# Rescheduling of the deferred MLP row-norm work between the output-projection loop and the first feed-forward loop

A Trainium2 kernel in Tile, reviewed for correctness before it was run.

## The reference

~~~python
import math
import jax, jax.numpy as jnp
from jax import lax
import numpy as np
D_MODEL = 1024
BATCH = 1
SEQ = 2048
DEPTH = 1
D_MIX = D_MODEL
GLA_WIDTH = D_MIX // 2
GLA_HEADS = 4
GLA_DK = GLA_WIDTH // 2 // GLA_HEADS
GLA_DV = GLA_WIDTH // GLA_HEADS
GLA_RANK = 16
GLA_TAU = 16.0
GLA_CHUNK = 64
DSA_WIDTH = D_MIX - GLA_WIDTH
DSA_HEADS = 8
DSA_DH = DSA_WIDTH // DSA_HEADS
DSA_PATTERN = ((128, 1), (512, 4), (2048, 16))
DSA_BLOCK = 128
REL_BUCKETS = 32
REL_MAX_DIST = 2048
D_FF = 4 * D_MODEL
EPS = 1e-6
NEG = -1e30
IN_SPLITS = (
    GLA_HEADS * GLA_DK,
    GLA_HEADS * GLA_DK,
    GLA_WIDTH,
    GLA_WIDTH,
    GLA_RANK,
    DSA_WIDTH,
    DSA_WIDTH,
    DSA_WIDTH,
)
D_IN = sum(IN_SPLITS)
kernel_name = "hymba_gla_dilated_swa_block"
def rmsnorm(x, g):
    xf = x.astype(jnp.float32)
    y = xf * lax.rsqrt(jnp.mean(xf * xf, axis=-1, keepdims=True) + EPS)
    return (y * g.astype(jnp.float32)).astype(x.dtype)
def t5_bucket(dist):
    max_exact = REL_BUCKETS // 2
    n = np.maximum(dist, 0)
    large = max_exact + (np.log(np.maximum(n, 1) / max_exact)
                         / math.log(REL_MAX_DIST / max_exact)
                         * (REL_BUCKETS - max_exact)).astype(np.int32)
    large = np.minimum(large, REL_BUCKETS - 1)
    return np.where(n < max_exact, n, large).astype(np.int32)
def gla_mixer(q, k, v, glog):
    B, S, H, dk = q.shape
    dv = v.shape[-1]
    C = GLA_CHUNK
    n = S // C
    f32 = jnp.float32
    q = (q.astype(f32) * dk ** -0.5).reshape(B, n, C, H, dk)
    k = k.astype(f32).reshape(B, n, C, H, dk)
    v = v.astype(f32).reshape(B, n, C, H, dv)
    b = jnp.cumsum(glog.astype(f32).reshape(B, n, C, H, dk), axis=2)
    b_last = b[:, :, -1]
    q_dec = q * jnp.exp(b)
    k_inv = k * jnp.exp(-b)
    k_end = k * jnp.exp(b_last[:, :, None] - b)
    causal = jnp.tril(jnp.ones((C, C), dtype=bool))
    att = jnp.einsum('bnihk,bnjhk->bnhij', q_dec, k_inv)
    att = jnp.where(causal, att, 0.0)
    o_intra = jnp.einsum('bnhij,bnjhv->bnihv', att, v)
    inc = jnp.einsum('bnjhk,bnjhv->bnhkv', k_end, v)
    def step(state, inp):
        decay, upd = inp
        return decay[..., None] * state + upd, state
    _, s_prev = lax.scan(step, jnp.zeros((B, H, dk, dv), f32),
                         (jnp.exp(b_last).swapaxes(0, 1), inc.swapaxes(0, 1)))
    s_prev = s_prev.swapaxes(0, 1)
    o_inter = jnp.einsum('bnihk,bnhkv->bnihv', q_dec, s_prev)
    return (o_intra + o_inter).reshape(B, S, H, dv)
def dilated_branch(q, k, v, rel_bias, window, dilation):
    B, S, H, Dh = q.shape
    L = DSA_BLOCK
    span = window // dilation
    unit = dilation * L
    Sp = -(-S // unit) * unit
    n = Sp // dilation
    nb = n // L
    f32 = jnp.float32
    def to_sub(t):
        t = jnp.pad(t, ((0, 0), (0, Sp - S), (0, 0), (0, 0)))
        return t.reshape(B, n, dilation, H, Dh).transpose(0, 2, 3, 1, 4)
    def band(t):
        tb = jnp.pad(t, ((0, 0), (0, 0), (0, 0), (L, 0), (0, 0))).reshape(B, dilation, H, nb + 1, L, Dh)
        return jnp.concatenate([tb[:, :, :, :-1], tb[:, :, :, 1:]], axis=4)
    qb = to_sub(q).reshape(B, dilation, H, nb, L, Dh)
    kb = band(to_sub(k))
    vb = band(to_sub(v))
    steps = L + np.arange(L)[:, None] - np.arange(2 * L)[None, :]
    in_band = (steps >= 0) & (steps <= span)
    key_idx = np.arange(nb)[:, None, None] * L + np.arange(2 * L)[None, None, :] - L
    mask = jnp.asarray(in_band[None] & (key_idx >= 0))
    bias = jnp.transpose(rel_bias[t5_bucket(steps * dilation)], (2, 0, 1)).astype(f32)
    s = jnp.einsum('bdhcqe,bdhcke->bdhcqk', qb, kb).astype(f32) + bias[:, None]
    s = jnp.where(mask, s, NEG)
    m = jnp.max(s, axis=-1, keepdims=True)
    p = jnp.exp(s - m)
    den = jnp.sum(p, axis=-1, keepdims=True)
    o = jnp.einsum('bdhcqk,bdhcke->bdhcqe', p, vb.astype(f32)) / den
    lse = (m + jnp.log(den))[..., 0]
    o = o.reshape(B, dilation, H, n, Dh).transpose(0, 3, 1, 2, 4).reshape(B, Sp, H, Dh)[:, :S]
    lse = lse.reshape(B, dilation, H, n).transpose(0, 3, 1, 2).reshape(B, Sp, H)[:, :S]
    return o, lse
def dilated_mixer(q, k, v, rel_bias):
    q = q * DSA_DH ** -0.5
    outs, lses = [], []
    for window, dilation in DSA_PATTERN:
        o, lse = dilated_branch(q, k, v, rel_bias, window, dilation)
        outs.append(o)
        lses.append(lse)
    w = jax.nn.softmax(jnp.stack(lses, axis=0), axis=0)
    return jnp.sum(w[..., None] * jnp.stack(outs, axis=0), axis=0)
def setup_inputs(seed: int = 0) -> dict:
    key = jax.random.key(seed)
    ks = jax.random.split(key, 16)
    f32 = jnp.float32
    nrm = lambda k, shape, scale: jax.random.normal(k, shape, f32) * scale
    return {
        "x": jax.random.normal(ks[0], (BATCH, SEQ, D_MODEL), f32),
        "attn_norm_g": 1.0 + nrm(ks[1], (DEPTH, D_MODEL), 0.02),
        "w_in": nrm(ks[2], (DEPTH, D_MODEL, D_IN), D_MODEL ** -0.5),
        "gla_gate_w2": nrm(ks[3], (DEPTH, GLA_RANK, GLA_HEADS * GLA_DK), GLA_RANK ** -0.5),
        "gla_gate_b": nrm(ks[4], (DEPTH, GLA_HEADS * GLA_DK), 0.1),
        "gla_norm_g": 1.0 + nrm(ks[5], (DEPTH, GLA_WIDTH), 0.02),
        "rel_bias": nrm(ks[6], (REL_BUCKETS, DSA_HEADS), 0.1),
        "w_out": nrm(ks[7], (DEPTH, D_MIX, D_MODEL), D_MIX ** -0.5),
        "mlp_norm_g": 1.0 + nrm(ks[8], (DEPTH, D_MODEL), 0.02),
        "w_ff1": nrm(ks[9], (DEPTH, D_MODEL, D_FF), D_MODEL ** -0.5),
        "w_ff2": nrm(ks[10], (DEPTH, D_FF, D_MODEL), D_FF ** -0.5),
        "final_norm_g": 1.0 + nrm(ks[11], (D_MODEL,), 0.02),
    }
def reference(x, attn_norm_g, w_in, gla_gate_w2, gla_gate_b, gla_norm_g, rel_bias,
              w_out, mlp_norm_g, w_ff1, w_ff2, final_norm_g):
    B, S, _ = x.shape
    split_at = [int(i) for i in np.cumsum(IN_SPLITS)[:-1]]
    h = x
    for l in range(DEPTH):
        nx = rmsnorm(h, attn_norm_g[l])
        proj = jnp.einsum('bsd,dp->bsp', nx, w_in[l])
        gq, gk, gv, gr, glow, dq, dk_, dv_ = jnp.split(proj, split_at, axis=-1)
        gate_pre = (jnp.einsum('bsr,rk->bsk', glow, gla_gate_w2[l]) + gla_gate_b[l]).astype(jnp.float32)
        glog = jax.nn.log_sigmoid(gate_pre) / GLA_TAU
        o_a = gla_mixer(gq.reshape(B, S, GLA_HEADS, GLA_DK),
                        gk.reshape(B, S, GLA_HEADS, GLA_DK),
                        gv.reshape(B, S, GLA_HEADS, GLA_DV),
                        glog.reshape(B, S, GLA_HEADS, GLA_DK))
        o_a = o_a * lax.rsqrt(jnp.mean(o_a * o_a, axis=-1, keepdims=True) + EPS)
        o_a = o_a * gla_norm_g[l].astype(jnp.float32).reshape(GLA_HEADS, GLA_DV)
        o_a = o_a.reshape(B, S, GLA_WIDTH) * jax.nn.silu(gr.astype(jnp.float32))
        o_b = dilated_mixer(dq.reshape(B, S, DSA_HEADS, DSA_DH),
                            dk_.reshape(B, S, DSA_HEADS, DSA_DH),
                            dv_.reshape(B, S, DSA_HEADS, DSA_DH),
                            rel_bias).reshape(B, S, DSA_WIDTH)
        mixed = jnp.concatenate([o_a, o_b], axis=-1).astype(h.dtype)
        h = h + jnp.einsum('bsm,md->bsd', mixed, w_out[l])
        nm = rmsnorm(h, mlp_norm_g[l])
        a = jnp.square(jax.nn.relu(jnp.einsum('bsd,df->bsf', nm, w_ff1[l])))
        h = h + jnp.einsum('bsf,fd->bsd', a, w_ff2[l])
    return rmsnorm(h, final_norm_g)
_drawn_inputs = setup_inputs
def setup_inputs(seed=0):
    import zlib
    import numpy as np
    out = dict(_drawn_inputs(seed))
    spreads = {}
    factors = {'attn_norm_g': 2.97,
     'gla_gate_b': 3.05,
     'gla_norm_g': 6.558,
     'rel_bias': 6.869,
     'mlp_norm_g': 10.689,
     'final_norm_g': 7.989}
    for name, (base, spread) in spreads.items():
        noise = np.random.default_rng([zlib.crc32(name.encode()), seed]).standard_normal(out[name].shape)
        drawn = base * np.exp(spread * noise) if base else spread * noise
        out[name] = __import__('jax').numpy.asarray(drawn.astype(out[name].dtype))
    for name, factor in factors.items():
        out[name] = (out[name] * factor).astype(out[name].dtype)
    return out
~~~

## The kernel before

This version passed the check below.

Parts that the change does not touch are left out, as marked.

~~~python
import math
from contextlib import ExitStack
import numpy as np
import concourse.bass as bass
import concourse.tile as tile
from concourse import mybir
from concourse.masks import make_identity
F32 = mybir.dt.float32
FR = mybir.dt.float32r
I32 = mybir.dt.int32
AF = mybir.ActivationFunctionType
OP = mybir.AluOpType
AX = mybir.AxisListType
S = 2048
D = 1024
NT = S // 128
HT = NT // 2
CH = D // 128
FF = 4096
EPS = 1e-6
BIG = 3e38
NEG = 1e30
GQ, GK, GV, GR, DQ, DK, DV = 0, 256, 512, 1024, 1552, 2064, 2576
DIL = (1, 4, 16)
SLOT = 2112
AHEAD, LAG = 3, 2
OTHER = [7, 9, 10, 11, 12, 13] + [14 * k + n for k in (1, 2, 3) for n in (0, 8, 10, 11, 12, 13)]
G0, GE = 8, 56
BANKS = {"a": 2, "c": 3, "d": 2, "o": 1}
SUMS = """14 = a00 + a02
# ... lines 31 to 57 left out
SUMS = [line.split() for line in SUMS.splitlines()]
EARLY, LATE = 5, 12
SINGLE = {0: "a10", 1: "a13", 2: "a32", 22: "a01"}
PRODUCTS = """1 . =00 +01 | +11
# ... lines 62 to 91 left out
PRODUCTS = [_product(line) for line in PRODUCTS.splitlines()]
NPH = len(PRODUCTS)
RESIDUAL = {(0, 1): 5, (3, 0): 6, (0, 0): 7, (1, 0): 8, (3, 1): 9, (2, 1): 10, (1, 1): 11, (2, 0): 14}
MADE = [int(w[0]) for w in SUMS if w[0][0] != "t"]
AT = {p: i for i, p in enumerate(MADE + list(SINGLE))}
def emit(tc, a, stop=99):
    nc = tc.nc
    V, A, G, T, SP = nc.vector, nc.scalar, nc.gpsimd, nc.tensor, nc.sync
    es = ExitStack()
    const = es.enter_context(tc.tile_pool(name="const", bufs=1))
    up = es.enter_context(tc.tile_pool(name="up", bufs=1))
    psum = es.enter_context(tc.tile_pool(name="psum", bufs=1, space=bass.MemoryType.PSUM))
    dram = es.enter_context(tc.tile_pool(name="dram", bufs=1, space=bass.MemoryType.DRAM))
    def ps(tag):
        return psum.tile([128, 512], F32, name="ps_" + tag, tag=tag, bufs=BANKS[tag])
    def slot(name, dt=F32, n=SLOT):
        return up.tile([128, SLOT], dt, name=name, tag="u", bufs=25)[:, :n]
# ... lines 109 to 122 left out
    ident = const.tile([128, 128], F32, name="ident")
    make_identity(nc, ident)
    perm = const.tile([128, 128], F32, name="perm")
# ... lines 126 to 128 left out
    pair = const.tile([128, 2], F32, name="pair")
# ... lines 130 to 132 left out
    stats = const.tile([128, 48], F32, name="stats")
# ... lines 134 to 170 left out
    gqD = dram.tile([2, 128, S], F32, name="gqD")
    gkD = dram.tile([2, 128, S], F32, name="gkD")
    gvD = dram.tile([S, 512], F32, name="gvD")
    srD = dram.tile([S, 512], F32, name="srD")
    glD = dram.tile([S, 256], F32, name="glD")
    qD = [dram.tile([128, 2, S], F32, name=f"qD{p}") for p in range(4)]
    kD = [dram.tile([128, 2, S], F32, name=f"kD{p}") for p in range(4)]
    vD = dram.tile([S, 512], F32, name="vD")
    vN = dram.tile([S, 512], F32, name="vN")
    boD = [[dram.tile([S, 132], F32, name=f"boD{p}_{b}") for b in range(2)] for p in range(4)]
    mixD = dram.tile([S, D], F32, name="mixD")
    hD = dram.tile([S, D], F32, name="hD")
    hTD = dram.tile([2, 7, 4, 128, 512], F32, name="hTD")
    actD = dram.tile([NPH, 128, 8, 2, 256], F32, name="actD")
    rowD = dram.tile([8, 3, 384], F32, name="rowD")
    rbD = [dram.tile([8, 128, 384], F32, name=f"rbD{d}") for d in range(3)]
# ... lines 187 to 191 left out
    small = const.tile([128, 96], F32, name="small")
    lows = [misc[:, 2 * D:2 * D + 50], small[:, :50].bitcast(FR)]
    GP = 1056
# ... lines 195 to 203 left out
    NG = len(groups)
# ... lines 205 to 215 left out
    TF = {j: [slot(f"tb{j}", FR) for _ in range(2 if j < 7 else 1)] for j in order}
    xt = slot("xt")
    TF[7].append(slot("wcomb", FR))
    TB = {j: [view(t, (4, 512)) for t in TF[j]] for j in order}
    xs = [t[:, D * q:D * q + D] for t in (xp, bp) for q in range(2)] + [c22[:, :D], last[:, :D]]
    xs += [xt[:, D * q:D * q + D] for q in range(2)]
    gD, wD = dram.tile([1, D], F32, name="gD"), dram.tile([17, 256], F32, name="wD")
    nTD = dram.tile([7, 4, 128, 512], F32, name="nTD")
# ... lines 224 to 268 left out
    FREE = {}
# ... lines 270 to 346 left out
    def block(n, k, t):
# ... lines 348 to 351 left out
        B = TB[((1, 2), (4, 3))[t // 4][k]]
        W = view(first_w[n][k], (2, 4, 256))
# ... lines 354 to 361 left out
    def product(at, i):
# ... lines 363 to 370 left out
        B, W = TB[j], comb(at, w)
# ... lines 372 to 458 left out
    X = {}
# ... lines 460 to 702 left out
    wsD = {j: dram.tile([2, 128, 2, 2, 512], F32, name=f"wsD{j}") for j in (1, 12)}
# ... lines 704 to 818 left out
    class Unit:
# ... lines 820 to 822 left out
        def scores(self):
# ... lines 824 to 826 left out
            O = self.b.O
# ... lines 828 to 887 left out
    def combine_load(pr, half):
        ts, u = slice(8 * half, 8 * half + 8), slot("cmb")
        R = [view(u[:, 1056 * b:], (8, 132)) for b in range(2)]
# ... lines 891 to 893 left out
    def combine(pr, t0, n, loaded, X):
        ts = slice(t0, t0 + n)
        R = [outs[pr, 0][:, ts], *[r[:, t0 % 8:t0 % 8 + n] for r in loaded]]
        at = (small if t0 < 8 else gst["small"])[:, t0 // 4 % 2 * 48 if n == 4 else 0:]
        E, Z, M = view(at, (3, n, 2)), view(at[:, 6 * n:], (2, n, 2)), view(at[:, 10 * n:], (n, 2))
        nm = [r[:, :, 130:132] for r in R]
        den = [r[:, :, 0:130:129] for r in R]
        W = X if pr == 3 else G
# ... lines 902 to 1051 left out
    WO, WB = {}, {}
# ... lines 1053 to 1072 left out
    wtD = dram.tile([4, 128, 2 * D], F32, name="wtD")
# ... lines 1074 to 1163 left out
    NU = len(units)
# ... lines 1165 to 1270 left out
    def mix_block(p, e, q, tag):
        t = tiles[2 * p + e]
        pv = view(ps(tag), (4, 128))
        for k in range(4):
            of = mxs[p][:, e, (4 * q + k) * 128:(4 * q + k + 1) * 128]
            T.transpose(pv[:, k], outs[3, 0][:, t, 1:129] if t < 8 and 4 * q + k == 7 else of, ident)
        return pv
    w1 = a["w_ff1"].rearrange("o (c p) n -> p (o c) n", p=128)
    NP = FF // 256
    order = (1, 2, 6, 5, 7, 3, 4)
    apart = [(g, j) for g in range(2) for j in order]
    mixed = [(0, 1), (0, 2), (0, 6), (1, 1), (0, 5), (1, 2), (0, 7), (1, 6), (0, 3), (1, 5), (0, 4), (1, 7), (1, 3), (1, 4)]
    jobs1 = [(g + n, j) for g in range(0, 2 * NP, 2) for n, j in (mixed if g in (0, NP - 2, NP) else apart)]
    raw1, acc1 = [], []
    def load_w1(g, halves=(0, 1)):
        if g < 2 * NP:
            if len(raw1) < 2:
                raw1.append(view(slot("w1raw"), (CH, 256)))
            g0 = g % NP * 256
            for k in halves:
                G.dma_start(raw1[g % 2][:, 4 * k:4 * k + 4], w1[:, 4 * k:4 * k + 4, g0:g0 + 256])
    def prep1(at):
        if at >= len(jobs1):
            return
        g, j = jobs1[at]
        r = raw1[g % 2]
        (a11, a12), (a21, a22) = [[r[:, 4 * k:4 * k + 4, n * 128:n * 128 + 128] for k in range(2)] for n in range(2)]
        c = combs0[at % 4]
        split(c[:, 0], c[:, 1], {1: a11, 2: a12, 6: a11, 5: a21, 7: a11, 3: a12, 4: a22}[j])
        if j == 2:
            V.tensor_tensor(a21, a21, a22, op=OP.add)
            V.tensor_tensor(a11, a21, a11, op=OP.subtract)
            V.tensor_tensor(a12, a12, a11, op=OP.subtract)
        if j == 6:
            V.tensor_tensor(a11, a22, a11, op=OP.subtract)
        if j in (7, 4):
            load_w1(g + 2, (0,) if j == 7 else (1,))
    tags = list("acdcadco")
    def bank():
        tags.append(tags.pop(0))
        return ps(tags[-1])
    xs1, ring1, even, odd, sums1, banks = [], [], [], [], [], {}
    def act_block(name, cs):
        i, k = int(name[1]), int(name[2])
        t, lo = divmod(i, 2)
        return cs[k % 2][:, 2 * (k // 2) + t, 256 * lo:256 * lo + 256]
    def act_sums(half, q, cs, which):
        if not ring1:
            ring1.extend([view(slot("ring1"), (8, 256)), view(xs1[0][:, 1024:], (4, 256))])
        outs_, temps = ring1
        for name, _, x, op, y in which:
            at = MADE.index(int(name)) if name[0] != "t" else None
            value = lambda v: (act_block(v, cs) if v[0] == "a" else temps[:, int(v[1])] if v[0] == "t"
                               else outs_[:, MADE.index(int(v)) % 8])
            dst = temps[:, int(name[1])] if at is None else outs_[:, at % 8]
            V.tensor_tensor(dst, value(x), value(y), op=OP.add if op == "+" else OP.subtract)
            if at is not None and at % 2:
                SP.dma_start(actD[at - 1:at + 1, :, q, half].rearrange("r p s -> p r s"), outs_[:, at % 8 - 1:at % 8 + 1])
            yield
    def product1(at):
        g, j = jobs1[at]
        half, gh = divmod(g, NP)
        q, par = divmod(gh, 2)
        if not xs1:
            xs1.append(slot("xs1"))
        cs = even if par == 0 else odd
        if len(cs) < (2, 1)[par]:
            cs.append(view(slot("acc1"), (4, 512)))
        C4 = cs[q % len(cs)]
        X = xs1[0][:, 512 * par:512 * par + 512]
        c11, c12, c21, c22 = [C4[:, n] for n in range(4)]
        both = (even[q % len(even)], C4)
        if j in (1, 2, 5):
            banks[par, j] = bank()
        p = banks[par, {6: 1, 7: 1, 4: 1, 3: 5}.get(j, j)]
        B, W = TB[j], combs0[at % 4]
        for c in range(4):
            mm3(p, W[:, 0, c], W[:, 1, c], B[0][:, c], B[1][:, c], c == 0 and j in (1, 2, 5), c == 3,
                skip_group_check=True)
        def square(v):
            A.activation(v, v, AF.Relu)
            A.activation(v, v, AF.Square)
        def single(n):
            for r, name in SINGLE.items():
                if int(name[2]) % 2 == par and 2 * (int(name[2]) // 2) + int(name[1]) // 2 == n:
                    SP.dma_start(actD[AT[r], :, q, half], act_block(name, both))
        if j in (1, 6, 5):
            A.activation(c22 if j == 5 else X, p, AF.Copy)
        elif j == 2:
            V.tensor_tensor(c11, p, X, op=OP.add)
            square(c11)
            single(0)
        elif j == 7:
            V.tensor_tensor(c22, p, c22, op=OP.add)
            square(c22)
            single(3)
        elif j == 3:
            V.tensor_tensor(c12, p, X, op=OP.add)
            square(c12)
            single(1)
            if par:
                sums1.append(act_sums(half, q, both, SUMS[EARLY:LATE]))
        else:
            A.activation(c21, p, AF.Relu)
            A.activation(c21, c21, AF.Square)
            single(2)
            sums1.append(act_sums(half, q, both, SUMS[LATE:] if par else SUMS[:EARLY]))
    def some_sums(n=3):
        for _ in range(n):
            while sums1 and next(sums1[0], 0) == 0:
                sums1.pop(0)
    order = (1, 2, 6, 5, 7, 3, 4)
    combs0, raw0, held0 = [], [], {}
    def raw_block(p, e, q):
        if p < 8:
            if not raw0:
                raw0.append(view(slot("ar"), (4, 4, 128)))
            A.activation(raw0[0][:, 2 * e + q], mix_block(p, e, q, "c"), AF.Copy)
    def prep0(g):
        if g >= 56:
            return
        if not combs0:
            combs0.extend(view(c[:, 1024 * q:], (2, 4, 128)) for c in [slot("mcomb", FR) for _ in range(2)]
                          for q in range(2))
        a11, a12, a21, a22 = [raw0[0][:, n] for n in range(4)]
        j, c = order[g % 7], combs0[g % 4]
        split(c[:, 0], c[:, 1], {1: a11, 2: a12, 6: a11, 5: a21, 7: a11, 3: a12, 4: a22}[j])
        if j == 2:
            V.tensor_tensor(a21, a21, a22, op=OP.add)
            V.tensor_tensor(a11, a21, a11, op=OP.subtract)
            V.tensor_tensor(a12, a12, a11, op=OP.subtract)
        if j == 6:
            V.tensor_tensor(a11, a22, a11, op=OP.subtract)
    def row_done(p, e):
        t = tiles[2 * p + e]
        SP.dma_start(hD[t * 128:t * 128 + 128], xhs[p][:, e])
        norms.append((norm_row, xhs[p][:, e], t))
        if e:
            norms.append((norm_sums, t, xhs[p]))
    def next_norm():
        if norms:
            f, *args = norms.pop(0)
            f(*args)
    def product0(g):
        p, j = g // 7, order[g % 7]
        if j in (1, 2, 5):
            held0[j] = ps({1: "a", 2: "o", 5: "d"}[j])
        b = held0[{6: 1, 7: 1, 4: 1, 3: 5}.get(j, j)]
        c = combs0[g % 4]
        for k in range(4):
            mm3(b, c[:, 0, k], c[:, 1, k], *wo_part(j, k), k == 0 and j in (1, 2, 5), k == 3, skip_group_check=True)
        e, n = {1: (0, 0), 2: (0, 0), 6: (0, 1), 3: (0, 1), 5: (1, 1), 7: (1, 1), 4: (1, 0)}[j]
        x = xhs[p][:, e, 512 * n:512 * n + 512]
        V.tensor_tensor(x, b, x, op=OP.add)
        if j in (3, 4):
            row_done(p, j == 4)
    def plain_rows(p, e):
        m = view(slot("mT", FR), (2, CH, 128))
        for q in range(2):
            split(*[m[:, i, 4 * q:4 * q + 4] for i in range(2)], mix_block(p, e, q, "c"))
        return m
    load_mix(0)
    nxt = plain_rows(0, 0)
    for at in range(4):
        p, e = divmod(at, 2)
        m = nxt
        if at == 0:
            load_x(0, True)
            tc.keep_in_program_order(SP.dma_start(gM, bcast_row(a["mlp_norm_g"], D)))
        if at in (0, 2):
            nxt = plain_rows(p, 1)
            load_mix(p + 1)
            load_x(p + 1)
        if at == 1:
            nxt = plain_rows(1, 0)
        mix_wo(at)
        if at == 3:
            for n in range(4):
                raw_block(2, n % 2, n // 2)
            load_mix(3)
            for g in range(14, 16):
                prep0(g)
        b = [ps("ad"[e]), ps("ad"[e])]
        parts_ = 2 if at < 2 else 1
        for q in range(parts_):
            for n in range(2):
                for c in range(q * CH // parts_, (q + 1) * CH // parts_):
                    mm3(b[n], m[:, 0, c], m[:, 1, c], *wo_part(((1, 12), (2, 3))[c // 4][n], c % 4), c == 0, c == CH - 1)
                if q == parts_ - 1:
                    x = xhs[p][:, e, 512 * n:512 * n + 512]
                    V.tensor_tensor(x, b[n], x, op=OP.add)
        next_norm()
        row_done(p, e)
        if at == 3:
            prep0(16)
    half0, half1 = token_pieces(0, -6, 110), token_pieces(1, 7 * (NP - 2) + 3, 130)
    for g in range(14, 56):
        p, i = divmod(g, 7)
        prep0(g + 3)
        product0(g)
        if i in (0, 1, 5):
            next_norm()
        if i == 2:
            load_x(p + 1)
            raw_block(p + 1, 0, 0)
            raw_block(p + 1, 1, 0)
        if i == 3:
            raw_block(p + 1, 0, 1)
        if i == 4:
            raw_block(p + 1, 1, 1)
            load_mix(p + 2)
        half0(g - 56)
        if g in (49, 53):
            load_w1(int(g > 49))
        if g >= 54:
            prep1(g - 54)
    w2 = a["w_ff2"].rearrange("o (c p) n -> p (o c) n", p=128)
    out2 = a["out"].rearrange("o s d -> (o s) d")
    raw_a, comb_a, raw_b, comb_b, state, fin = [], [], [], [], [], {}
    LAST = 4 * NPH
    def load_a(n, by=SP):
        if n < 2 * NPH:
            p, k = divmod(n, 2)
            if len(raw_a) < 2:
                raw_a.append(view(slot("ra"), (4, 512)))
            by.dma_start(raw_a[n % 2], actD[AT[p], :, 4 * k:4 * k + 4].rearrange("p q h s -> p q (h s)"))
    def prep_a(n):
        if n >= LAST:
            return
        if len(comb_a) < 3:
            comb_a.append(view(slot("ca", FR), (2, 2, 512)))
        c, r = comb_a[n % 3], raw_a[n // 2 % 2][:, n % 2 * 2:n % 2 * 2 + 2]
        if PRODUCTS[n // 4][0] > 0:
            split(c[:, 0], c[:, 1], r)
        else:
            A.activation(c[:, 0], r, AF.Copy, scale=-1.0)
            V.scalar_tensor_tensor(c[:, 1], r, -1.0, c[:, 0].bitcast(F32), op0=OP.mult, op1=OP.subtract)
        if n % 2:
            wanted.append(n // 2 + 2)
    fetched, wanted = {}, []
    def w2_part(n, k, m):
        first = 8 * (n % 4) + 2 * (k % 2) + k // 2
        return w2[:, first:first + 5:4, 512 * m:512 * m + 512]
    def state_of(n):
        if len(state) < 2:
            state.extend(view(slot("bs"), (4, 512)) for _ in range(2))
        return state[n % 4 // 2][:, n % 2 * 2:n % 2 * 2 + 2]
    def fetch_b(n):
        if n >= LAST:
            return
        if not raw_b:
            raw_b.extend(view(v[:, 1024 * e:], (2, 512)) for v in [slot("rb2") for _ in range(2)] for e in range(2))
        fetched[n] = []
        for op, k, m in PRODUCTS[n // 4][2]:
            if op != "=":
                v = raw_b[turns[0] % 4]
                turns[0] += 1
                (SP if n < 4 else G).dma_start(v, w2_part(n, k, m))
                fetched[n].append((op, v))
    def update_b(n, engines=None):
        if n >= LAST:
            return
        v = state_of(n)
        for op, k, m in PRODUCTS[n // 4][2]:
            if op == "=":
                SP.dma_start(v, w2_part(n, k, m))
        sums = fetched.pop(n)
        for e, (op, r) in enumerate(sums):
            (engines or ((G,), (V, V))[len(sums) - 1])[e].tensor_tensor(v, v, r, op=OP.add if op == "+" else OP.subtract)
    def prep_b(n):
        if n >= LAST:
            return
        if len(comb_b) < 3:
            comb_b.append(view(slot("cb", FR), (2, 2, 512)))
        v = comb_b[n % 3]
        split(v[:, 0], v[:, 1], state_of(n))
    def output(C, row, i, late=None, last=False):
        scr = fin["scr"][:, 512 * (i % 2):512 * (i % 2) + 512]
        ss, part = stat(2), stat()
        first, other = (0, 1) if late is None else (1 - late, late)
        gs = [fin["g"][:, 512 * n:512 * n + 512] for n in range(2)]
        def early():
            A.activation(scr, C[first], AF.Square, accum_out=ss[:, 0:1])
            if late is not None and i != 2:
                G.tensor_tensor(C[first], C[first], gs[first], op=OP.mult)
            A.activation(part, ss[:, 0:1], AF.Copy, bias=EPS, scale=1.0 / D)
        def rest():
            A.activation(scr, C[other], AF.Square, accum_out=ss[:, 1:2])
            r = rstd_of(ss[:, 1:2], D, bias=part)
            V.scalar_tensor_tensor(C[other], C[other], r, gs[other], op0=OP.mult, op1=OP.mult)
            if late is not None and i != 2:
                A.activation(C[first], C[first], AF.Copy, scale=r)
            else:
                V.scalar_tensor_tensor(C[first], C[first], r, gs[first], op0=OP.mult, op1=OP.mult)
            for n in (other, first):
                (A if last and n == first else SP).dma_start(out2[row:row + 128, 512 * n:512 * n + 512], C[n])
        early()
        return rest
    h6 = hD.rearrange("(h t s m p) n -> t s p h m n", h=2, t=2, s=2, m=2)
    acc2, done_at = {}, {}
    for n, (_, _, _, targets) in enumerate(PRODUCTS):
        for _, k, m in targets:
            done_at[k] = n
    began = {}
    for n, (_, _, _, targets) in enumerate(PRODUCTS):
        for _, k, m in targets:
            began.setdefault((k, m), n)
    def begin(ph):
        if "g" not in fin and ph >= 2:
            v = slot("gf")
            fin["g"], fin["scr"] = v[:, :D], v[:, D:2 * D]
            SP.dma_start(fin["g"], bcast_row(a["final_norm_g"], D))
        for (k, m), n in RESIDUAL.items():
            if n == ph:
                for h in range(2):
                    G.dma_start(acc2[k, m][:, 2 * h:2 * h + 2],
                                h6[k // 2, k % 2, :, h, :, 512 * m:512 * m + 512], accum_op=OP.add)
    def taken(ph, i, p):
        done = [k for k, n in done_at.items() if ph == (n if n > NPH - 4 else n + 1)]
        late = {k: m for _, k, m in PRODUCTS[ph][3] if k in done} if ph == NPH - 1 else {}
        half, block = divmod(i, 2)
        def out_of(k):
            return output([acc2[k, n][:, i] for n in range(2)], 1024 * half + 256 * k + 128 * block, i, late.get(k),
                          ph == NPH - 1 and i == 3)
        rests = [out_of(k) for k in done if k in late]
        for op, k, m in PRODUCTS[ph][3]:
            if began[k, m] == ph:
                if i == 0:
                    acc2[k, m] = view(slot("sum"), (4, 512))
                A.activation(acc2[k, m][:, i], p, AF.Copy, scale=1.0 if op == "+" else -1.0)
                continue
            v = acc2[k, m][:, i]
            V.tensor_tensor(v, v, p, op=OP.add if op == "+" else OP.subtract)
        rests.extend(out_of(k) for k in done if k not in late)
        for rest in rests:
            rest()
    def mm2(p, n, c, i, first):
        l, r = comb_a[n % 3], comb_b[n % 3]
        tk = slice(i * 128, i * 128 + 128)
        mm3(p, l[:, 0, c, tk], l[:, 1, c, tk], r[:, 0, c], r[:, 1, c], first and n % 4 == 0 and c == 0,
            n % 4 == 3 and c == 1, skip_group_check=True)
    for at in range(len(jobs1)):
        prep1(at + 2)
        some_sums(4 if jobs1[at][0] // 2 in (NP // 2 - 1, NP // 2) and at % 14 < 5 else 3)
        product1(at)
        if at in (1, 2, 4):
            next_norm()
        half0(at)
        half1(at)
        n = at + 6 - len(jobs1)
        if n == 0:
            load_a(0)
        if 0 <= n < 4:
            fetch_b(n)
            update_b(n, (V, V))
        if n == 3:
            load_a(1)
        if n in (3, 5):
            prep_b(n // 2 - 1)
            prep_a(n // 2 - 1)
            fetch_b(n // 2 + 3)
    some_sums(99)
    held2 = [None, None]
    left = None
    for ph, (_, chained, _, _) in enumerate(PRODUCTS):
        if not chained:
            held2[ph % 2] = [ps(t) for t in ("acdc", "adco")[ph % 2]]
        P = held2[ph % 2]
        for k in range(4):
            n = 4 * ph + k
            while wanted:
                load_a(wanted.pop(), A)
            update_b(n + 4)
            if n + 6 not in fetched:
                fetch_b(n + 6)
            prep_a(n + 2)
            prep_b(n + 2)
            if k == 1:
                begin(ph)
            if left:
                taken(ph - 1, k, left[k])
            if ph < NPH - 1 or k < 2:
                for c in range(2):
                    for i in range(4):
                        mm2(P[i], n, c, i, not chained)
        left = P
    for i in range(4):
        for n in (LAST - 2, LAST - 1):
            for c in range(2):
                mm2(left[i], n, c, i, False)
        taken(NPH - 1, i, left[i])
    es.close()
def _order():
    r, i = np.divmod(np.arange(128), 8)
    return 16 * i + r
def _buckets(dist):
    n = np.maximum(dist, 0)
    large = 16 + (np.log(np.maximum(n, 1) / 16) / math.log(2048 / 16) * 16).astype(np.int32)
    return np.where(n < 16, n, np.minimum(large, 31)).astype(np.int32)
def _constants():
    onehot = np.zeros((33, 3, 384), np.float32)
    steps = 255 - np.arange(384)
    for d, dil in enumerate(DIL):
        row = np.where((steps >= 0) & (steps <= 128), _buckets(steps * dil), 32)
        onehot[row, d, np.arange(384)] = 1.0
    o = _order()
    cum = np.zeros((128, 130), np.float32)
    first = (o < 64).astype(np.float32)
    cum[:, :128] = (o[:, None] <= o[None, :]).astype(np.float32) - first[:, None]
    cum[:, 128] = first
    cum[:, 129] = 1.0 - first
    causal = (o[:, None] <= o[None, :]).astype(np.int32)
    return {"c_onehot": onehot, "c_cum": cum / 16.0, "c_causal": causal}
_INS = ["x", "attn_norm_g", "w_in", "gla_gate_w2", "gla_gate_b", "gla_norm_g", "rel_bias", "w_out",
        "mlp_norm_g", "w_ff1", "w_ff2", "final_norm_g"]
def build(nc, inputs, stop=99):
    arrays, aps = {}, {}
    for name in _INS:
        arrays[name] = np.ascontiguousarray(inputs[name])
    arrays.update(_constants())
    for name, v in arrays.items():
        aps[name] = nc.dram_tensor(name, v.shape, mybir.dt.from_np(v.dtype), kind="ExternalInput").ap()
    aps["out"] = nc.dram_tensor("out", (1, S, D), F32, kind="ExternalOutput").ap()
    with tile.TileContext(nc, schedule_with_timeline_sim=True) as tc:
        emit(tc, aps, stop)
    return arrays
def kernel(**inputs):
    import concourse.bacc as bacc
    from concourse.bass_utils import run_bass_kernel_spmd
    nc = bacc.Bacc("TRN2", target_bir_lowering=False, num_devices=1)
    arrays = build(nc, inputs)
    r = run_bass_kernel_spmd(nc, [arrays], core_ids=[0])
    return r.results[0]["out"]
~~~

## The change

The row norms and their token sums for the MLP input are queued in `norms` and emitted one at a time between matmul products. The change moves the last of this work out of the tail of the output-projection loop and spreads it over later jobs of the first feed-forward loop. The early products of that loop can then start with less competing work on the vector and scalar engines. The second half of the tokens is not read until about job 101, so the work has room to move.

~~~diff
--- before.py
+++ after.py
@@ -1467,9 +1467,9 @@
     for g in range(14, 56):
         p, i = divmod(g, 7)
         prep0(g + 3)
         product0(g)
-        if i in (0, 1, 5):
+        if i in (0, 1, 5) and g < 54:
             next_norm()
         if i == 2:
             load_x(p + 1)
             raw_block(p + 1, 0, 0)
@@ -1612,9 +1612,9 @@
     for at in range(len(jobs1)):
         prep1(at + 2)
         some_sums(4 if jobs1[at][0] // 2 in (NP // 2 - 1, NP // 2) and at % 14 < 5 else 3)
         product1(at)
-        if at in (1, 2, 4):
+        if at in (4, 6, 8):
             next_norm()
         half0(at)
         half1(at)
         n = at + 6 - len(jobs1)
~~~

## The check

The check is the build for the chip, then a run in the instruction-level simulator with its race detector on. The run must end, and the outputs must be finite and agree with the reference within bounds. The ways it can end:

A. it passes
B. a data race: two accesses to the same memory (SBUF, PSUM or DRAM) that nothing orders, a PSUM bank conflict among them
C. a semaphore race: a wait that different increments can meet, or an increment or clear that is not ordered with a wait and can change what the wait sees
D. deadlock or hang: instructions wait on each other for ever, whether the build finds the cycle, the simulator stops, or the run times out
E. NaN or inf turns up in an output or on the way
F. wrong values: finite, but they differ from the reference by more than the check allows
G. a read of memory that was never written or still holds another tile's data, or an access out of bounds
H. the build refuses the kernel: no space, an operand or instruction that the hardware rules do not allow, or a check of the builder such as low-precision accumulation
I. the chip stops the program with an error

## The review, before the run

The change alters only when `next_norm()` is called. `next_norm` pops one entry and does nothing on an empty list, so the first check is pops against appends.

**Appends.** `row_done` appends one `norm_row`, and if `e` is set also one `norm_sums`. Eight pairs give 16 rows + 8 sums = 24 entries.

**Pops, first loop (`for at in range(4)`).** `next_norm()` runs before `row_done`.
- at=0 finds an empty list.
- The other three pops take row(0,0), row(0,1) and sums0.
- Three entries remain: row(1,0), row(1,1), sums1.

**Pops, g loop before the change.** Each p appends three entries: a row at i=5 (j=3), then a row and a sum at i=6 (j=4). It pops at i=0, 1 and 5.
- Every p therefore starts with three queued entries and ends with three.
- For p=7, g=49 pops row(6,0), g=50 pops row(6,1) and g=54 pops sums6.
- row(7,0), row(7,1) and sums7 are left. The old `if at in (1, 2, 4)` took exactly these.
- Total effective pops: 3 + 18 + 3 = 24. The old schedule balanced with nothing to spare.

**Pops after the change.** `and g < 54` removes exactly one pop, the one at g=54 (p=7, i=5).
- The queue leaving the loop is [sums6, row(7,0), row(7,1), sums7], which is four entries.
- `if at in (4, 6, 8)` still supplies only three, so sums6, row(7,0) and row(7,1) are emitted.
- sums7 stays in the list. No visible later code drains `norms`; `some_sums(99)` drains only `sums1`.
- Total: 3 + 17 + 3 = 23 of 24.

**What the lost entry feeds.** `norm_sums` receives `xhs[p]`, the pair's rows. The bodies of `norm_sums` and `token_pieces` are not shown. The names and shapes indicate that `norm_sums` fills part of the pair's data in `hTD` ([2, 7, 4, 128, 512]), and that `half0` and `half1` load the `TB[j]` operands from it.
- Half 0 is given -6 (g=50) as its first job, so pairs 6 and 7 must belong to half 1. Even the old code emitted sums6 only at g=54.
- With sums7 missing, the blocks of `hTD[1]` that it should fill for the last pair have no writer. `hTD` is a bufs=1 DRAM tile with its own name, so no older valid data lies underneath.
- `half1` loads them from about job 101 and splits them, and `product1` multiplies them.
- The simulator's fill for unwritten memory is NaN. It passes through the split, the matmuls, Relu and Square, `actD` and the output rows.

Tile cannot repair this. It orders the accesses it is given, and no write was emitted. The rest of `hTD` is written, so the tile does not look wholly unwritten at build.

**Other suspicions.**
- Ordering: sums6 at at=4 still precedes half 1's loads by nearly a hundred jobs. Half 0 does not need pair 6 or 7.
- SBUF slots (tag `u`, 25): `xhs[6]` lives to at=4 and `xhs[7]` to at=8. A rough count at at=4 is up to 14 TB, 2 combs, 2 raw1, xs1, 2 acc1, 2 xhs, `gM` and perhaps one scratch, which is about 25. `ring1` first appears after at=10, when the rows are gone. This is tight but plausible; the omitted allocations leave some risk of a slot deadlock.
- PSUM: at jobs 4, 6 and 8 the held banks are one each of `a`, `d` and `c`. `c` has two free, `a` and `d` one each, and `o` is free. The sequence from `bank()` is unchanged.
- Races and semaphores: Tile generates all synchronisation, and the change adds no manual ordering.
- Shapes, dtypes and instruction legality are unchanged.
- Residual rows: `row_done` still writes `hD` for every row, so the residual add is unaffected.

The place that deserves least trust is the pair of edited conditions taken together: one pop removed, none added. The remaining doubt is whether the missing write is reported as NaN or as a read of unwritten memory.

Chances: A 4%, B 1%, C 1%, D 7%, E 49%, F 5%, G 31%, H 1%, I 1%.

Forecast: E

## The result

The version produced NaN or inf.

~~~text
NonfiniteError: hTD_106 has 16384 nan elements, 50%
~~~

## The repair

A later version passed the same check. Against the failing version:

~~~diff
--- before.py
+++ after.py
@@ -1462,19 +1462,19 @@
         next_norm()
         row_done(p, e)
         if at == 3:
             prep0(16)
     half0, half1 = token_pieces(0, -6, 110), token_pieces(1, 7 * (NP - 2) + 3, 130)
     for g in range(14, 56):
         p, i = divmod(g, 7)
         prep0(g + 3)
         product0(g)
-        if i in (0, 1, 5) and g < 54:
+        if i in (0, 1, 5):
             next_norm()
         if i == 2:
             load_x(p + 1)
             raw_block(p + 1, 0, 0)
             raw_block(p + 1, 1, 0)
         if i == 3:
             raw_block(p + 1, 0, 1)
         if i == 4:
             raw_block(p + 1, 1, 1)
~~~

## Why

**The fault.** One deferred job too few is emitted, because the change edits two conditions that together drain one queue.

- `if i in (0, 1, 5) and g < 54:` removes one call of `next_norm()`. With `p, i = divmod(g, 7)`, the only trip with g ≥ 54 and i in (0, 1, 5) is g=54 (p=7, i=5).
- `if at in (4, 6, 8):` replaces `if at in (1, 2, 4):`. Both make three calls, so nothing replaces the call that was removed.

**The count.** `row_done` appends one `norm_row` per row and one `norm_sums` per pair. Eight pairs give 24 entries.

- The `for at in range(4)` loop pops three. Its first call finds the list empty.
- The g loop popped 6 × 3 = 18 before the change and 17 after it.
- The feed-forward loop pops three in both versions.
- The totals are 24 before and 23 after.

**The order.** The queue is first in, first out.

1. At p=7, g=49 pops row(6,0) and g=50 pops row(6,1).
2. Row(7,0) is appended at g=54, then row(7,1) and sums7 at g=55.
3. The queue leaving the loop is sums6, row(7,0), row(7,1), sums7.
4. Jobs 4, 6 and 8 take the first three.
5. `norm_sums` for pair 7 is never called. `next_norm` raises no error over an entry left in the list, so the kernel builds.

**The message.** `hTD_106 has 16384 nan elements, 50%` means that 32768 elements were examined. Each innermost block of `hTD` is [128, 512].

The two rows of a pair sit in the two token blocks of the seven-product scheme. `mix_block(p, e, q, ...)` and `raw0[0][:, 2 * e + q]` show the same arrangement in the output projection. A pair then fills one innermost block of each of the seven parts, and four pairs fill one half of the tokens. On that reading 16384 is 128 × 128, 128 columns of one pair's block. The 32768 elements are 256 × 128, the same columns of two pairs' blocks. The half that is finite fits pair 6, whose sums were still emitted at job 4. The NaN half fits pair 7. The simulator fills memory that was never written with NaN, and no other write of those columns is shown.

**The repair.** Removing `and g < 54` is the whole repair. The g=54 pop takes sums6 again, and the queue enters the feed-forward loop as row(7,0), row(7,1), sums7. Jobs 4, 6 and 8 empty it.

This cures the fault, because the missing write is emitted again. The later schedule `if at in (4, 6, 8):` stays in the passing version, so moving the calls later was harmless. `half1` is given 7 × (16 − 2) + 3 = 101 as its first job, long after job 8. Keeping `g < 54` and adding a fourth job to the tuple would also balance the count; that was not run.

**Not settled.** The bodies of `norm_sums` and `token_pieces` are left out. The exact load that met the NaN, and the split of the 32768 elements between two pairs' blocks, are inferred from shapes and counts.

## On a chip

Yes: the write of pair 7's sums to `hTD` is absent from the program, so a chip would load whatever bytes that DRAM held and compute feed-forward results from them that nothing makes right, with no error promised. This rests on the code's count of calls; nothing shown says what unwritten DRAM holds on a chip, and no chip run is shown.

## The review in hindsight

The forecast of E was right, and so was the cause. The deciding step was to count pops against appends over every loop instead of judging whether the new positions were late enough: "Total: 3 + 17 + 3 = 23 of 24." Writing out the queue in order then named the lost entry, sums7, and so the buffer, `hTD`, that the tool later named. The passing version confirms this: it keeps the later jobs and restores only the removed call.

There is one small flaw. The review followed the NaN through the split, the matmuls, `actD` and the output rows. The message names `hTD` itself, so the check objected at the DRAM tile and no such journey was needed. With the fill value known to be NaN, that also bore on its 31% for a read of unwritten memory.

The slot tally of "about 25" was left open as a deadlock risk. The failing version was built and ran as far as the NaN, and the repaired version keeps jobs 4, 6 and 8 and passes, so a lack of slots stopped neither.

## What to carry to other kernels

When a change moves calls that drain a queue of deferred work, count the entries appended and the calls made over all loops, edge trips included, before asking whether the new times are safe. A drain function that does nothing on an empty list will not complain about a leftover either, and here the build gave no error. Write out the queue's contents at each loop boundary: the entry left over names the work that is missing, here the write of a buffer. A later schedule can be sound while the count is wrong, as the repaired version shows by keeping the later jobs.
